# A change to a kernel

A Trainium2 kernel in raw Bass. Each change is traced through the code before it is run; then its result is given, and at the end why.

## The inputs

From the reference program:

~~~python
D_MODEL = 2048
BATCH = 1
SEQ = 256
DEPTH = 2
CHUNK = 64
EPS = 1e-6
M_HEADS = 8
M_DV = D_MODEL // 2 // M_HEADS
M_DK = M_DV // 2
M_CONV = 4
G_HEADS = 4
G_DV = D_MODEL // 2 // G_HEADS
G_DK = G_DV // 2
G_RANK = 16
G_TAU = 16.0
S5_GROUP = 16
S5_GROUPS = D_MODEL // S5_GROUP
S5_STATE = 64
D_FF = ((8 * D_MODEL) // 3 + 127) // 128 * 128
FFN_CONV = 3
M_QK = M_HEADS * M_DK
M_V = M_HEADS * M_DV
G_QK = G_HEADS * G_DK
G_V = G_HEADS * G_DV
SPLITS = (M_QK, M_QK, M_V, M_V, M_HEADS, M_HEADS, G_QK, G_QK, G_V, G_V, G_RANK)
SPLIT_IDX = tuple(np.cumsum(SPLITS)[:-1].tolist())
IN_WIDTH = sum(SPLITS)
MIX_WIDTH = M_V + G_V
N_EVEN = (DEPTH + 1) // 2
N_ODD = DEPTH // 2
kernel_name = "hybrid_mlstm_gla_s5_streaming_encoder"
~~~

The reference program's inputs, by name, type and shape:

~~~text
x: float32 [1, 256, 2048]
norm_mix: float32 [2, 2048]
norm_ffn: float32 [2, 2048]
ffn_w_up: float32 [2, 2048, 11008]
ffn_conv_w: float32 [2, 3, 11008]
ffn_conv_b: float32 [2, 11008]
ffn_w_down: float32 [2, 5504, 2048]
norm_final: float32 [2048]
w_in: float32 [1, 2048, 6176]
m_conv_w: float32 [1, 4, 1024]
m_conv_b: float32 [1, 1024]
m_b_igate: float32 [1, 8]
m_b_fgate: float32 [1, 8]
m_head_norm: float32 [1, 1024]
g_w_gate: float32 [1, 16, 512]
g_b_gate: float32 [1, 512]
g_head_norm: float32 [1, 1024]
w_out: float32 [1, 2048, 2048]
s5_lambda_re: float32 [1, 128, 64]
s5_lambda_im: float32 [1, 128, 64]
s5_log_dt: float32 [1, 128]
s5_b_re: float32 [1, 128, 64, 16]
s5_b_im: float32 [1, 128, 64, 16]
s5_c_re: float32 [1, 128, 16, 64]
s5_c_im: float32 [1, 128, 16, 64]
s5_d: float32 [1, 2048]
s5_w_glu: float32 [1, 2048, 2048]
s5_b_glu: float32 [1, 2048]
~~~

## The kernel

This version passes the check below. Parts that the changes do not touch are left out, as marked.

~~~python
import math
from contextlib import ExitStack, contextmanager
import concourse.bass as bass
from concourse import mybir
P = 128
D = 2048
L = 256
KT = D // P
FF = ((8 * D) // 3 + P - 1) // P * P
FT = FF // P
EPS = 1e-6
M_HEADS, M_DV, M_DK = 8, 128, 64
G_HEADS, G_DV, G_DK, G_RANK, G_TAU = 4, 256, 128, 16, 16.0
HEADS = M_HEADS + G_HEADS
S5_P, S5_N = 16, 64
S5_G = D // S5_P
PAIRS = S5_G // 2
T5 = 8
C5 = L // T5
HALF = KT // 2 * C5
SLOTS = 4
BT = 8
BW = BT * P
RING = 4
LEAD = 2
DOWN_BLOCKS = [8, 7, 7, 7, 7, 7]
IN_TILES = 49
B_IN, B_OUT = 0, 2 * IN_TILES
B_UP0 = B_OUT + 2 * KT
B_DN0 = B_UP0 + 4 * FT
B_GLU = B_DN0 + 6 * KT
B_UP1 = B_GLU + 2 * KT
B_DN1 = B_UP1 + 4 * FT
B_END = B_DN1 + 6 * KT
V_GROUPS, V_BLOCKS = 4, 8
Q_OUT = IN_TILES - KT
Q_UP0 = Q_OUT + KT
Q_DN0 = Q_UP0 + 2 * FT
Q_GLU = Q_DN0 + KT
Q_UP1 = Q_GLU + KT
Q_DN1 = Q_UP1 + 2 * FT
N_UP0 = Q_OUT - 1
N_GLU = N_UP0 + 2 * FT
N_UP1 = N_GLU + KT
COLS = {}
_at = 0
for _name, _n in (("g_mix0", KT), ("g_ffn0", KT), ("g_mix1", KT), ("g_ffn1", KT), ("g_final", KT),
                  ("up0", FT * 8), ("up1", FT * 8), ("mconv", 8 * 5), ("b_i", 1), ("b_f", 1),
                  ("b_g", G_HEADS), ("g_mhead", M_HEADS), ("g_ghead", 2 * G_HEADS), ("s5_d", KT),
                  ("b_glu", KT), ("gqk_scale", 2 * G_HEADS),
# ... lines 51 to 53 left out
NCOLS = _at
class Chain:
    def __init__(self, eng, sem):
        self.eng, self.sem, self.n, self.off = eng, sem, 0, 0
    def __call__(self, ins):
        self.n += 1
        ins.then_inc(self.sem, 1)
        self.eng.wait_ge(self.sem, self.off + self.n)
    @contextmanager
    def loop(self, start, end, per):
        n0 = self.n
        with self.eng.Fori(start, end) as i:
            self.off = per * (i - start)
            yield i
            assert self.n - n0 == per, f"{self.n - n0} steps in the body"
        self.n, self.off = n0 + per * (end - start), 0
def hybrid_encoder(nc, t, out):
    f32, f32r, i32, u32 = mybir.dt.float32, mybir.dt.float32r, mybir.dt.int32, mybir.dt.uint32
    ACT, ALU = mybir.ActivationFunctionType, mybir.AluOpType
    V, A, G, TE = nc.vector, nc.scalar, nc.gpsimd, nc.tensor
    MUL, ADD, SUB, MAX, MIN = ALU.mult, ALU.add, ALU.subtract, ALU.max, ALU.min
    ctx = ExitStack()
    with ctx:
        def sem(name):
            return ctx.enter_context(nc.semaphore(name))
        def sb(name, shape, dt=f32):
            return ctx.enter_context(nc.sbuf_tensor(name, shape, dt))
        s5_pt = nc.dram_tensor("s5_pt", [KT, P, 4 * 2 * P], f32, kind="Internal").ap()
        s5_c = nc.dram_tensor("s5_c", [KT, P, 2 * 4 * P], f32, kind="Internal").ap()
        KROW = 2 * P - S5_P
        s5_k = nc.dram_tensor("s5_k", [KT * P, KROW], f32, kind="Internal").ap()
        u_dram = nc.dram_tensor("u_dram", [P, T5, KT * C5], f32, kind="Internal").ap()
        y_dram = nc.dram_tensor("y_dram", [P, T5, KT * C5], f32, kind="Internal").ap()
# ... lines 87 to 90 left out
        with ExitStack() as phase:
            def ph(name, shape, dt=f32):
                return phase.enter_context(nc.sbuf_tensor(name, shape, dt))
# ... lines 94 to 103 left out
        with ExitStack() as phase:
            t_op = phase.enter_context(nc.sbuf_tensor("t_op", [P, SLOTS, T5, P], f32))
            c_op = phase.enter_context(nc.sbuf_tensor("c_op", [P, SLOTS, T5, P], f32))
# ... lines 107 to 116 left out
        ut = sb("ut", [P, 2, 4, L])
        th = sb("th", [P, 2, L])
        lowt = sb("lowt", [P, 2, L])
        sumt = sb("sumt", [P, 2, L])
        cgv = sb("cgv", [P, 2, L])
        cg, cv = cgv[:, 0, :], cgv[:, 1, :]
        powers = sb("powers", [P, T5 + 1, 2, PAIRS])
        coef = sb("coef", [P, 2, PAIRS])
# ... lines 125 to 135 left out
        with ExitStack() as phase:
            aa = ph("aa", [P, FT, 2, L], f32r)
            ah, al = aa[:, :, 0, :], aa[:, :, 1, :]
        with ExitStack() as phase:
# ... lines 140 to 145 left out
        psum = [ctx.enter_context(nc.psum_tensor(f"bank{i}", [P, 512], f32)) for i in range(8)]
        acc = psum[0:2]
        pb = psum[2:8]
        def col(name, j=0, n=P):
            return par[0:n, COLS[name] + j:COLS[name] + j + 1]
        z6 = cv.rearrange("p (a b) -> p a b", a=4)
        ones_l = ones[:, 0:1].broadcast_to([P, L])
        sq = cgv[:, :, :].rearrange("p a b -> p (a b)")
# ... lines 154 to 158 left out
        dd, rss, rr = rstd[0:HEADS, :], sqt_root[0:HEADS, :], ssq[0:HEADS, :]
        glr = cv[0:G_RANK, :]
        wg = nt[0:G_RANK, 0:2, :].rearrange("p a b -> p (a b)")
        neg_m, exp_m = sqt[0:HEADS, :], ssq[0:M_HEADS, :]
# ... lines 163 to 165 left out
        def group(x, q):
            return x[:, :, 4 * q:4 * q + 4, :].rearrange("p j k c -> p k j c")
        def tiles(x, q):
            return x[:, 4 * q:4 * q + 4, :].rearrange("p k (j c) -> p k j c", j=T5)
        def slot(q):
            return p_op[:, q % 2, :, :, :].rearrange("p m a n -> p (m a n)").rearrange(
                "p (k j c) -> p k j c", k=4, j=T5)
# ... lines 173 to 175 left out
        MAGIC = 1.5 * 2.0 ** 23
# ... lines 177 to 181 left out
        tile_read = sem("tile_read")
        low_done, conv_new = sem("low_done"), sem("conv_new")
        gate_new, glu_new = sem("gate_new"), sem("glu_new")
        consts_ready, masks_ready = sem("consts_ready"), sem("masks_ready")
        act_chain, dve_chain, pool_chain = sem("act_chain"), sem("dve_chain"), sem("pool_chain")
        ssq_ready, norm_sum, norm_root = sem("ssq_ready"), sem("norm_sum"), sem("norm_root")
        u_new, xh_new, xl_new = sem("u_new"), sem("xh_new"), sem("xl_new")
        tanh_done = sem("tanh_done")
        a_new, ah_new, al_new = sem("a_new"), sem("ah_new"), sem("al_new")
        fin_new, out_sem = sem("fin_new"), sem("out_sem")
        s5_kt_new, s5_kt_turned = sem("s5_kt_new"), sem("s5_kt_turned")
# ... lines 193 to 217 left out
        def place(b0, n, j):
            return (b0 + j) % RING, (b0 + j) // RING + 1, n // RING
        def act_split(a, b0, n, i, js):
            for j in js:
                s, first, per = place(b0, n, j)
                a.wait_ge(raw_full[s], 16 * first + 16 * per * i)
                if b0 + j >= RING or not isinstance(i, int):
                    a.wait_ge(block_used, b0 + j - RING + 1 + n * i)
                A.activation(hi[:, s, :], raw[:, s, :], ACT.Copy).then_inc(hi_done, 1)
        def dve_split(v, b0, n, i, js):
            for j in js:
                s, _, _ = place(b0, n, j)
                v.wait_ge(hi_done, b0 + j + 1 + n * i)
                V.tensor_tensor(lo[:, s, :], raw[:, s, :], hi[:, s, :].bitcast(f32),
                                SUB).then_inc(lo_done, 1)
# ... lines 233 to 252 left out
        def low_half(a, q, used, **kw):
            a.wait_ge(block_used, used)
            A.activation(lowt[:, q % 2, :], acc[q % 2][:, L:], ACT.Copy, **kw).then_inc(low_done, 1)
        def joined(v, q, low):
            v.wait_ge(low_done, low)
            return V.tensor_tensor(sumt[:, q % 2, :], acc[q % 2][:, 0:L], lowt[:, q % 2, :], ADD)
        def pool_squares(g, chain, n, q0, new=tile_read):
            g.wait_ge(new, q0 + 1)
            chain(G.tensor_tensor(ssq[:, :], h[:, 0, :], h[:, 0, :], MUL))
            for i in range(1, KT - 1):
                g.wait_ge(new, q0 + 1 + i)
                chain(G.tensor_tensor(sqt[:, :], h[:, i, :], h[:, i, :], MUL))
                chain(G.tensor_tensor(ssq[:, :], ssq[:, :], sqt[:, :], ADD))
            g.wait_ge(new, q0 + KT)
            chain(G.tensor_tensor(sqt[:, :], h[:, KT - 1, :], h[:, KT - 1, :], MUL))
            G.tensor_tensor(ssq[:, :], ssq[:, :], sqt[:, :], ADD).then_inc(ssq_ready, 1)
            g.wait_ge(ssq_ready, n - 1)
        def pe_norm(p, n):
            p.wait_ge(ssq_ready, n - 1)
            TE.matmul(pb[5][:, 0:L], ones[:, :], ssq[:, :], start=True, stop=True).then_inc(norm_sum, 1)
        def act_norm(a, n):
            a.wait_ge(norm_sum, n)
            A.activation(sqt_root[:, :], pb[5][:, 0:L], ACT.Sqrt, bias=col("eps"),
                         scale=1.0 / D).then_inc(norm_root, 1)
        def dve_norm(v, chain, n):
            v.wait_ge(norm_root, n)
            chain(V.reciprocal(rstd[:, :], sqt_root[:, :]))
        def dve_scaled(v, n, gain):
            for q in range(4):
                if q >= 2:
                    v.wait_ge(xl_new, 4 * (n - 1) + q - 1)
                for k in range(4 * q, 4 * q + 4):
                    last = V.scalar_tensor_tensor(ut[:, q % 2, k % 4, :], h[:, k, :], col(gain, k),
                                                  rstd[:, :], MUL, MUL)
                last.then_inc(u_new, 1)
                if q >= 1:
                    dve_low(v, n, q - 1)
            dve_low(v, n, 3)
        def dve_low(v, n, q):
            v.wait_ge(xh_new, 4 * (n - 1) + q + 1)
            V.tensor_tensor(xl[:, 4 * q:4 * q + 4, :], ut[:, q % 2, :, :],
                            xh[:, 4 * q:4 * q + 4, :].bitcast(f32), SUB).then_inc(xl_new, 1)
        def act_high(a, n):
            for q in range(4):
                a.wait_ge(u_new, 4 * (n - 1) + q + 1)
                A.activation(xh[:, 4 * q:4 * q + 4, :], ut[:, q % 2, :, :], ACT.Copy).then_inc(xh_new, 1)
        block = ctx.enter_context(nc.Block())
        @block.sync
        def _(sp):
# ... lines 302 to 306 left out
            def fetch(b0, n, i, j, src, width):
                s, _, _ = place(b0, n, j)
                if b0 + j >= RING or not isinstance(i, int):
                    sp.wait_ge(lo_done, b0 + j - RING + 1 + n * i)
                sp.dma_start(raw[:, s, 0:width], src).then_inc(raw_full[s], 16)
            def fetch_columns(name, b0, blocks, base=0):
                w = t[name]
                for j in range(4):
                    fetch(b0, 4, 0, j, w[base + j, :, :], BW)
                with sp.Fori(1, blocks // 4) as i:
                    for j in range(4):
                        fetch(b0, 4, i, j, w[base + 4 * i + j, :, :], BW)
            def fetch_down(name, b0, before=None, start=0):
                w = t[name]
                def pair(i):
                    for m in range(2):
                        if before is not None:
                            before(i, m)
                        k = 0
                        for j, nk in enumerate(DOWN_BLOCKS):
                            fetch(b0, 12, i, 6 * m + j, w[2 * i + m, :, k * P:(k + nk) * P], nk * P)
                            k += nk
# ... lines 329 to 332 left out
            def load_bc(i, s):
                kt = 2 * i + s
                if isinstance(i, int):
                    sp.wait_ge(x_free, 1)
                else:
                    sp.wait_ge(s5_kt_new, kt - 1)
                    sp.wait_ge(s5_pt_new, kt - 1)
                for part, name in enumerate(("s5_b", "s5_c")):
                    sp.dma_start(bc_in[:, s, part, :, :, :].rearrange("p m a n -> p (m a n)"),
                                 t[name][:, bass.ds(kt * 4 * 2 * S5_P, 4 * 2 * S5_P)]).then_inc(bc_full[s], 16)
# ... lines 343 to 345 left out
            fetch_columns("w_out", B_OUT, 2 * KT)
            fetch_columns("up0", B_UP0, 4 * FT)
            fetch_down("down0", B_DN0, before=load_bc, start=1)
            w = t["glu"]
# ... lines 350 to 353 left out
            def load_p(i, s, wait):
                kt = SLOTS * i + s
                if wait:
                    sp.wait_ge(x_done, kt - SLOTS + 1)
                sp.dma_start(p_op[:, s, :, :, :].rearrange("p m a n -> p (m a n)"),
                             s5_pt[kt, :, :]).then_inc(p_full[s], 16)
            def load_c(i, s, wait):
                kt = SLOTS * i + s
                if wait:
                    sp.wait_ge(y_done, kt - SLOTS + 1)
                for part in range(2):
                    for two in range(2):
                        sp.dma_start(c_op[S5_N * part:S5_N * (part + 1), s, two::2, :],
                                     s5_c[kt, S5_N * two:S5_N * (two + 1), 4 * P * part:4 * P * (part + 1)]
                                     .rearrange("p (m n) -> p m n", m=4)).then_inc(c_full[s], 16)
            def load_t(i, s, wait):
                kt = SLOTS * i + s
                if wait:
                    sp.wait_ge(t_done, kt - SLOTS + 1)
                for r in range(T5):
                    sp.dma_start(t_op[S5_P * r:S5_P * (r + 1), s, :, :],
                                 s5_k[bass.ds(kt * P, P), S5_P * r:S5_P * r + P]
                                 .rearrange("(g p) n -> p g n", p=S5_P)).then_inc(t_full[s], 16)
# ... lines 377 to 414 left out
            with sp.Fori(1, KT // 2) as i:
                for j in range(4):
                    fetch(B_GLU, 4, i, j, w[4 * i + j, :, :], BW)
            fetch_columns("up1", B_UP1, 4 * FT)
            fetch_down("down1", B_DN1)
            for q in range(4):
# ... lines 421 to 424 left out
        def _(g):
# ... lines 426 to 432 left out
            TWO_PI = (6.28125, 1.9350051879882812e-3, 3.0199157663e-7)
# ... lines 434 to 443 left out
            HALVINGS = 8
            chain(G.tensor_scalar(z5[:, 6:8, :], z5[:, 6:8, :], 2.0 ** -HALVINGS, None, MUL))
            def cmul(o, x, y, tmp=(12, 13)):
                G.tensor_tensor(o[0], x[0], y[0], MUL)
                G.tensor_tensor(z(tmp[0]), x[1], y[1], MUL)
                G.tensor_tensor(o[1], x[0], y[1], MUL)
                chain(G.tensor_tensor(z(tmp[1]), x[1], y[0], MUL))
                G.tensor_tensor(o[0], o[0], z(tmp[0]), SUB)
                chain(G.tensor_tensor(o[1], o[1], z(tmp[1]), ADD))
# ... lines 453 to 510 left out
            def input_powers(i, s):
                kt = 2 * i + s
                g.wait_ge(s5_b_new, kt + 1)
                for part in range(2):
# ... lines 515 to 524 left out
                    else:
                        ins.then_inc(s5_pt_new, 1)
                        g.wait_ge(s5_pt_new, kt + 1)
            with chain.loop(0, KT // 2, 6) as i:
                input_powers(i, 0)
                input_powers(i, 1)
# ... lines 531 to 534 left out
        def _(a):
# ... lines 536 to 551 left out
            with a.Fori(0, 4) as i:
                for m in range(2):
                    act_split(a, B_IN + 4, 4, i, range(2 * m, 2 * m + 2))
                    low_half(a, 1 + m, B_IN + 4 + 2 * m + 4 * i,
                             scale=par[:, bass.ds(COLS["gqk_scale"] + 2 * i + m, 1)])
            def tanh_of_conv(i, m):
                a.wait_ge(conv_new, 1 + m + 2 * i)
                A.activation(th[:, m, :], cg[:, :], ACT.Tanh, scale=0.5).then_inc(tanh_done, 1)
            def conv_tile(i, m):
                act_split(a, B_IN + 20, 4, i, range(2 * m, 2 * m + 2))
                if m == 1:
                    tanh_of_conv(i, 0)
                elif not isinstance(i, int):
                    tanh_of_conv(i - 1, 1)
                low_half(a, 9 + m, B_IN + 20 + 2 * m + 4 * i)
            conv_tile(0, 0)
            conv_tile(0, 1)
            with a.Fori(1, 4) as i:
                conv_tile(i, 0)
                conv_tile(i, 1)
            tanh_of_conv(3, 1)
            a.wait_ge(rows_new, 1)
            A.activation(exp_m, rows[:, 4, :], ACT.Exp, scale=-1.0).then_inc(em_new, 1)
            for i in range(8):
                act_split(a, B_IN + 36, 4, i, range(2))
                a.wait_ge(gla_x, i + 1)
                A.activation(xk[:, i % 2, :, :], xk[:, i % 2, :, :], ACT.Exp,
                             scale=1.0 / G_TAU).then_inc(gla_e, 1)
                act_split(a, B_IN + 36, 4, i, range(2, 4))
                if i % 2 == 1:
                    g = i // 2
                    a.wait_ge(block_used, B_IN + 34 + V_BLOCKS * (g + 1))
                    A.activation(vals[:, 1, 4 * P * g:4 * P * (g + 1)], (pb[5] if g % 2 == 0 else acc[1])[:, :],
                                 ACT.Copy).then_inc(v_copied, 1)
            def numerators(m):
                a.wait_ge(num_done, m + 1)
                if m >= 1:
                    a.wait_ge(rows_done, m)
                if m < M_HEADS:
                    A.activation(nt[:, m, :], pb[4][:, 0:L], ACT.Copy)
                    A.activation(sq[:, 0:L], pb[4][:, 0:L], ACT.Square).then_inc(num_read, 1)
                else:
                    x = 2 * m - M_HEADS
                    A.activation(nt[:, x:x + 2, :], pb[4][:, :].rearrange("p (a b) -> p a b", a=2), ACT.Copy)
                    A.activation(sq, pb[4][:, :], ACT.Square).then_inc(num_read, 1)
            for k in range(16):
                b = B_IN + 68 + 2 * k
                act_split(a, b, 4, 0, range(2))
                if 0 <= k - 5:
                    numerators(k - 5)
                m = k - 3
                if 0 <= m < M_HEADS:
                    a.wait_ge(xe_new, m + 1)
                    A.activation(xe[:, m % 2, :, :], xe[:, m % 2, :, :], ACT.Exp).then_inc(e_new, 1)
                low_half(a, 17 + k, b)
                if k >= 2:
                    a.wait_ge(gate_new, k - 1)
                a.wait_ge(tile_read, 18 + k)
                A.activation(th[:, k % 2, :], sumt[:, (17 + k) % 2, :], ACT.Tanh,
                             scale=0.5).then_inc(tanh_done, 1)
            numerators(HEADS - 1)
            a.wait_ge(dd_new, 1)
            A.activation(rss, rss, ACT.Sqrt, bias=col("eps", n=HEADS),
                         scale=col("inv_dv", n=HEADS)).then_inc(root_rows, 1)
            for k in range(KT):
                a.wait_ge(mix_new, k + 1)
                A.activation(xh[:, k, :], ut[:, 0, k % 4, :], ACT.Copy).then_inc(mixh_new, 1)
            with a.Fori(0, KT // 2) as i:
                act_split(a, B_OUT + LEAD, 4, i, range(4))
            def ffn(b_up, b_dn, q_up, n, layer):
                act_norm(a, n)
                act_high(a, 2 + layer)
                def high(i):
                    a.wait_ge(a_new, layer * FT + i + 1)
                    A.activation(ah[:, bass.ds(i, 1), :], th[:, 1:2, :], ACT.Copy).then_inc(ah_new, 1)
                def up_pair(i, first):
                    act_split(a, b_up + LEAD, 4, i, range(0, 2))
                    if not first:
                        high(i - 1)
                    low_half(a, q_up, b_up + 2 + 4 * i)
                    act_split(a, b_up + LEAD, 4, i, range(2, 4))
                    a.wait_ge(conv_new, 8 + 2 * layer * FT + 1 + 2 * i)
                    A.activation(th[:, 0, :], cg[:, :], ACT.Tanh, scale=0.5).then_inc(tanh_done, 1)
                    low_half(a, q_up + 1, b_up + 4 + 4 * i)
                up_pair(0, True)
                with a.Fori(1, FT) as i:
                    up_pair(i, False)
                high(FT - 1)
                if layer == 0:
                    for i in range(2):
                        down_and_store(i, 0)
                        down_and_store(i, 1)
                    with a.Fori(2, KT // 2) as i:
                        down_and_store(i, 0)
                        down_and_store(i, 1)
                    store_c(KT // 2 - 1, 1)
                    store_pt_k(KT // 2 - 1, 0)
                    store_pt_k(KT // 2 - 1, 1)
                else:
                    with a.Fori(0, KT // 2 - 1) as i:
                        act_split(a, b_dn + LEAD, 12, i, range(12))
                    act_split(a, b_dn + LEAD, 12, KT // 2 - 1, range(12 - LEAD))
            def store_c(i, s):
                kt = 2 * i + s
                a.wait_ge(s5_kt_new, kt + 1)
                a.dma_start(s5_c[kt, :, :].rearrange("p (m n) -> p m n", m=8),
                            cp[:, s, :, :, S5_P:].rearrange("p a m n -> p (a m) n")).then_inc(s5_dma_c[s], 16)
            def store_pt_k(i, s):
                kt = 2 * i + s
                a.wait_ge(s5_kt_turned, kt + 1)
                if not (isinstance(i, int) and kt == 0):
                    a.wait_ge(s5_dma_pt, 16 * kt)
                    a.wait_ge(s5_dma_k, 16 * kt)
                A.activation(pt_t[:, 0:512], pb[0][:, :], ACT.Copy)
                A.activation(pt_t[:, 512:1024], pb[1][:, :], ACT.Copy)
                A.activation(k_pad[:, P - S5_P:], pb[2][:, 0:P], ACT.Copy).then_inc(s5_p_out, 1)
                a.wait_ge(s5_p_out, kt + 1)
                a.dma_start(s5_pt[kt, :, :], pt_t[:, :]).then_inc(s5_dma_pt, 16)
                a.dma_start(s5_k[bass.ds(kt * P, P), :], k_pad[:, :]).then_inc(s5_dma_k, 16)
            def down_and_store(i, m):
                act_split(a, B_DN0 + LEAD, 12, i, range(6 * m, 6 * m + 3))
                if not (isinstance(i, int) and 2 * i + m == 0):
                    store_c(*((i - 1, 1) if m == 0 else (i, 0)))
                act_split(a, B_DN0 + LEAD, 12, i, range(6 * m + 3, 6 * m + 6))
                if not (isinstance(i, int) and i == 0):
                    store_pt_k(i - 1, m)
            ffn(B_UP0, B_DN0, Q_UP0, 2, 0)
            act_norm(a, 3)
            def uk_copy(i, s, wait):
                kt = 2 * i + s
                if wait:
                    a.wait_ge(x_done, kt - 1)
                A.activation(uk[:, s], uu[:, :, kt, :], ACT.Copy).then_inc(uk_new, 1)
            a.wait_ge(u_in[0], 16 * T5)
            for s in range(2):
                uk_copy(0, s, False)
            with a.Fori(1, KT // 4) as i:
                for s in range(2):
                    uk_copy(i, s, True)
            a.wait_ge(u_in[1], 16 * T5)
            with a.Fori(KT // 4, KT // 2) as i:
                for s in range(2):
                    uk_copy(i, s, True)
            def own_steps_in(i, s, wait):
                kt = 2 * i + s
                if wait:
                    a.wait_ge(t_done, kt - 1)
                A.activation(uk[:, s], uu[:, :, kt, :], ACT.Copy).then_inc(ut_new, 1)
            def own_steps_out(i, s):
                kt = 2 * i + s
                a.wait_ge(t_done, kt + 1)
                for two in range(2):
                    last = A.activation(ys[:, two::2, kt, :],
                                        pb[2 * s + two][:, 0:P].rearrange("p (m c) -> p m c", m=4), ACT.Copy)
                last.then_inc(t_read, 1)
            a.wait_ge(x_done, KT)
            own_steps_in(0, 0, False)
            own_steps_in(0, 1, False)
            own_steps_out(0, 0)
            with a.Fori(1, KT // 2) as i:
                own_steps_in(i, 0, True)
                own_steps_out(i - 1, 1)
                own_steps_in(i, 1, True)
                own_steps_out(i, 0)
            own_steps_out(KT // 2 - 1, 1)
            def xk_copy(i, s, wait):
                kt = 2 * i + s
                if wait:
                    a.wait_ge(y_done, kt - 1)
                for part in range(2):
                    for two in range(2):
                        last = A.activation(xk5[S5_N * part:S5_N * (part + 1), s, :, two, :],
                                            xs[S5_N * two:S5_N * (two + 1), part, bass.ds(4 * kt, 4), 0:C5],
                                            ACT.Copy)
                last.then_inc(xk_new, 1)
            a.wait_ge(x_scanned, 1)
            def gelu_tanh(q):
                a.wait_ge(gl_t, q + 1)
                A.activation(slot(q), slot(q), ACT.Tanh, scale=math.sqrt(2 / math.pi)).then_inc(gl_th, 1)
            def gelu_high(q):
                a.wait_ge(yg_new, q + 1)
                A.activation(tiles(xh, q), group(ys, q), ACT.Copy).then_inc(glh_new, 1)
# ... lines 734 to 744 left out
            with a.Fori(0, KT // 2) as i:
                for m in range(2):
                    act_split(a, B_GLU + LEAD, 4, i, range(2 * m, 2 * m + 2))
                    low_half(a, Q_GLU + m, B_GLU + 2 * m + 2 + 4 * i)
                    a.wait_ge(tile_read, Q_GLU + 1 + m + 2 * i)
                    A.activation(th[:, m, :], sumt[:, (Q_GLU + m) % 2, :], ACT.Tanh, scale=0.25,
                                 bias=hb_glu[:, bass.ds(2 * i + m, 1)]).then_inc(tanh_done, 1)
            ffn(B_UP1, B_DN1, Q_UP1, 4, 1)
            act_norm(a, 5)
        @block.vector
        def _(v):
# ... lines 756 to 809 left out
            def conv(q, low, used, o, base, taps):
                joined(v, q, low).then_inc(tile_read, 1)
                v.wait_ge(tile_read, used)
                x = sumt[:, q % 2, :]
                chain(V.tensor_scalar(o[:, :], x, par[:, bass.ds(base + taps - 1, 1)],
                                      par[:, bass.ds(base + taps, 1)], MUL, ADD))
                for d in range(1, taps):
                    ins = V.scalar_tensor_tensor(o[:, d:L], x[:, 0:L - d],
                                                 par[:, bass.ds(base + taps - 1 - d, 1)], o[:, d:L],
                                                 MUL, ADD)
                    if d < taps - 1:
                        chain(ins)
                ins.then_inc(conv_new, 1)
            def silu(i, m):
                v.wait_ge(tanh_done, 1 + m + 2 * i)
                chain(V.scalar_tensor_tensor(mqk[:, bass.ds(2 * i + m, 1), :], th[:, m:m + 1, :], 1.0,
                                             cgv[:, 0:1, :], ADD, MUL))
            def conv_tile(i, m):
                dve_split(v, B_IN + 20, 4, i, range(2 * m, 2 * m + 2))
                if m == 1:
                    silu(i, 0)
                elif not isinstance(i, int):
                    silu(i - 1, 1)
                conv(9 + m, 9 + m + 2 * i, 10 + m + 2 * i, cg, COLS["mconv"] + 5 * (2 * i + m), 4)
            conv_tile(0, 0)
            conv_tile(0, 1)
            with chain.loop(1, 4, 2 * 4) as i:
                conv_tile(i, 0)
                conv_tile(i, 1)
            silu(3, 1)
            def value_half(g):
                v.wait_ge(block_used, B_IN + 34 + V_BLOCKS * (g + 1))
                banks = pb[4:6] if g % 2 == 0 else acc
                V.tensor_scalar(vals[:, 0, 4 * P * g:4 * P * (g + 1)], banks[0][:, :], 1.0, None,
                                MUL).then_inc(v_staged, 1)
            V.memset(at[:, :, :, :], 0.0)
            def gla_scale(m):
                s, n = m % 2, P >> m
                v.wait_ge(gla_e, m + 1)
                xv = xk[:, s, :, :].rearrange("p h (j a w) -> p (h j) a w", a=2, w=n)
                qv = gqk[:, 0:4, :].rearrange("p h (j a w) -> p (h j) a w", a=2, w=n)
                kv = gqk[:, 4:8, :].rearrange("p h (j a w) -> p (h j) a w", a=2, w=n)
                V.tensor_tensor(xv[:, :, 0, :], xv[:, :, 0, :], kv[:, :, 0, :], MUL)
                V.tensor_tensor(xv[:, :, 1, :], xv[:, :, 1, :], qv[:, :, 1, :], MUL).then_inc(gla_qk, 1)
# ... lines 854 to 871 left out
                if i == 0:
                    v.wait_ge(a_turned, 1)
                    V.tensor_scalar(a_t[:, :, :], pb[3][:, 0:2 * M_HEADS].rearrange("p (a b) -> p a b", a=2),
                                    1.0, None, MUL).then_inc(a_t_new, 1)
                gla_scale(i)
                dve_split(v, B_IN + 36, 4, i, range(2, 4))
                if i >= 2:
                    gla_copy(i - 2)
                if i % 2 == 1:
                    value_half(i // 2)
            def exponents(m):
                s = m % 2
                v.wait_ge(nm_bc, m + 1)
                V.tensor_scalar(xe[:, s, 0:2, :].rearrange("p a t -> p (a t)"), pb[s][:, 0:L],
                                a_t[:, 0, m:m + 1], 0.0, ADD, MIN)
                V.tensor_scalar(xe[:, s, 2, :], pb[s][:, P:L], a_t[:, 1, m:m + 1], 0.0, ADD,
                                MIN).then_inc(xe_new, 1)
            def weights(m):
                s = m % 2
                v.wait_ge(e_masked, m + 1)
                v.wait_ge(s_done, m + 1)
                if m >= 2:
                    v.wait_ge(num_done, m - 1)
                V.scalar_tensor_tensor(st[:, s, :, :].rearrange("p a t -> p (a t)"), pb[2 + s][:, 0:384],
                                       M_DK ** -0.5 / 4, xe[:, s, :, :].rearrange("p a t -> p (a t)"),
                                       MUL, MUL).then_inc(st_new, 1)
            for k in range(16):
                dve_split(v, B_IN + 68 + 2 * k, 4, 0, range(2))
                if k < 3:
                    gla_copy(6 + k)
                if 0 <= k - 3 < M_HEADS:
                    exponents(k - 3)
                if 0 <= k - 4 < M_HEADS:
                    weights(k - 4)
                joined(v, 17 + k, 17 + k).then_inc(tile_read, 1)
                v.wait_ge(tanh_done, 8 + 1 + k)
                if k < M_HEADS:
                    V.tensor_scalar(gates[:, k, :], th[:, k % 2, :], 1.0, None, ADD).then_inc(gate_new, 1)
                else:
                    V.scalar_tensor_tensor(gates[:, k, :], th[:, k % 2, :], 1.0, sumt[:, (17 + k) % 2, :],
                                           ADD, MUL).then_inc(gate_new, 1)
            chain(V.memset(dd, 1.0))
            v.wait_ge(rows_done, HEADS)
            v.wait_ge(em_new, 1)
            chain(V.tensor_scalar(dd[0:M_HEADS, :], pb[5][0:M_HEADS, 0:L], 1.0, None, MUL))
            chain(V.scalar_tensor_tensor(dd[0:M_HEADS, :], dd[0:M_HEADS, :], -1.0, dd[0:M_HEADS, :], MUL, MAX))
            chain(V.tensor_tensor(dd[0:M_HEADS, :], dd[0:M_HEADS, :], exp_m, MAX))
            chain(V.reciprocal(dd, dd))
            chain(V.tensor_tensor(rss, pb[5][0:HEADS, L:], dd, MUL))
            V.tensor_tensor(rss, rss, dd, MUL).then_inc(dd_new, 1)
            v.wait_ge(root_rows, 1)
            chain(V.reciprocal(rss, rss))
            V.tensor_tensor(rr, rss, dd, MUL).then_inc(rr_new, 1)
            def mix_low(k):
                v.wait_ge(mixh_new, k + 1)
                V.tensor_tensor(xl[:, k, :], ut[:, 0, k % 4, :], xh[:, k, :].bitcast(f32), SUB).then_inc(mixl_new, 1)
            for k in range(KT):
                v.wait_ge(rr_bc, k + 1)
                gain = col("g_mhead", k) if k < M_HEADS else col("g_ghead", k - M_HEADS)
                chain(V.scalar_tensor_tensor(ut[:, 1, k % 4, :], nt[:, k, :], gain, pb[k % 2][:, 0:L], MUL, MUL))
                V.scalar_tensor_tensor(ut[:, 0, k % 4, :], ut[:, 1, k % 4, :], 0.5, gates[:, k, :],
                                       MUL, MUL).then_inc(mix_new, 1)
                if k >= 1:
                    mix_low(k - 1)
            mix_low(KT - 1)
            def residual_tile(i, m, q0, used):
                v.wait_ge(block_used, used)
                chain(V.tensor_tensor(h[:, 2 * i + m, :], acc[(q0 + m) % 2][:, 0:L], h[:, 2 * i + m, :], ADD))
                V.tensor_tensor(h[:, 2 * i + m, :], acc[(q0 + m) % 2][:, L:], h[:, 2 * i + m, :],
                                ADD).then_inc(tile_read, 1)
            with chain.loop(0, KT // 2, 2) as i:
                for m in range(2):
                    dve_split(v, B_OUT + LEAD, 4, i, range(2 * m, 2 * m + 2))
                    residual_tile(i, m, Q_OUT, B_OUT + 2 * m + 2 + 4 * i)
            def ffn(b_up, b_dn, q_up, q_dn, n, layer, gain):
                dve_norm(v, chain, n)
                dve_scaled(v, 2 + layer, gain)
                n_up = (N_UP0, N_UP1)[layer]
                def product(i):
                    v.wait_ge(tanh_done, 24 + layer * (FT + KT) + 1 + i)
                    chain(V.scalar_tensor_tensor(cg[:, :], th[:, 0, :], 1.0, cg[:, :], ADD, MUL))
                    V.scalar_tensor_tensor(th[:, 1, :], cg[:, :], 0.5, cv[:, :], MUL, MUL).then_inc(a_new, 1)
                def low(i):
                    v.wait_ge(ah_new, layer * FT + 1 + i)
                    V.tensor_tensor(al[:, bass.ds(i, 1), :], th[:, 1:2, :],
                                    ah[:, bass.ds(i, 1), :].bitcast(f32), SUB).then_inc(al_new, 1)
                def up_pair(i, first):
                    dve_split(v, b_up + LEAD, 4, i, range(0, 2))
                    if not first:
                        product(i - 1)
                        v.wait_ge(a_new, layer * FT + i)
                    conv(q_up, n_up + 1 + 2 * i, q_up + 1 + 2 * i, cg, COLS[f"up{layer}"] + 8 * i, 3)
                    dve_split(v, b_up + LEAD, 4, i, range(2, 4))
                    if not first:
                        low(i - 1)
                    conv(q_up + 1, n_up + 2 + 2 * i, q_up + 2 + 2 * i, cv, COLS[f"up{layer}"] + 4 + 8 * i, 3)
                up_pair(0, True)
                with chain.loop(1, FT, 5) as i:
                    up_pair(i, False)
                product(FT - 1)
                low(FT - 1)
                if layer == 0:
                    down_and_form(0, 0)
                    down_and_form(0, 1)
                    with chain.loop(1, KT // 2, 12) as i:
                        down_and_form(i, 0)
                        down_and_form(i, 1)
                else:
                    def down(i, js):
                        for m in range(2):
                            dve_split(v, b_dn + LEAD, 12, i, js[m])
                            residual_tile(i, m, q_dn, b_dn + 6 * m + 6 + 12 * i)
                    with chain.loop(0, KT // 2 - 1, 2) as i:
                        down(i, (range(6), range(6, 12)))
                    down(KT // 2 - 1, (range(6), range(6, 12 - LEAD)))
            def cmul_powers(o, x0, y0, x1, y1, s, signal=None):
                o = o.rearrange("p m (r c) -> p m r c", c=S5_P)
                w = pq_cp[:, :, :, :].rearrange("p a m (r c) -> p a m r c", c=S5_P)
                for d, x, y in ((0, x0, y0), (1, x1, y1)):
                    last = V.tensor_tensor(
                        w[:, d], x.unsqueeze(2).broadcast_to([P, 4, T5 + 1, S5_P]),
                        pw[:, s, :, :, y].unsqueeze(3).broadcast_to([P, 4, T5 + 1, S5_P]), MUL)
                chain(last)
                ins = V.tensor_tensor(o, w[:, 0], w[:, 1], SUB)
                if signal is None:
                    chain(ins)
                else:
                    ins.then_inc(signal, 1)
            def down_and_form(i, s):
                kt = 2 * i + s
                first = isinstance(i, int)
                dve_split(v, B_DN0 + LEAD, 12, i, range(6 * s, 6 * s + 1))
                v.wait_ge(bc_full[s], 32 * i + 32)
                if not first:
                    v.wait_ge(s5_kt_turned, kt - 1)
                    v.wait_ge(s5_dma_c[s], 16 * i)
                if not (first and s == 0):
                    v.wait_ge(s5_pt_new, kt)
                    v.wait_ge(s5_kt_new, kt)
                pairs = bass.ds(4 * kt, 4)
                chain(V.tensor_scalar(pw[:, s, :, :, :].rearrange("p m r a -> p r a m"),
                                      powers[:, :, :, pairs], 1.0, None, MUL))
                br, bi = bc_in[:, s, 0, :, 0, :], bc_in[:, s, 0, :, 1, :]
                cr, ci = bc_in[:, s, 1, :, 0, :], bc_in[:, s, 1, :, 1, :]
                fr = coef[:, 0, pairs].unsqueeze(2).broadcast_to([P, 4, S5_P])
                fi = coef[:, 1, pairs].unsqueeze(2).broadcast_to([P, 4, S5_P])
                w = [pq_cp[:, x % 2, :, S5_P * (x // 2):S5_P * (x // 2 + 1)] for x in range(4)]
                for o, x, y in zip(w, (br, bi, br, bi), (fr, fi, fi, fr)):
                    last = V.tensor_tensor(o, x, y, MUL)
                chain(last)
                V.tensor_scalar(cneg[:, :, :], cr, -1.0, None, MUL)
                for two in range(2):
                    rows2 = slice(S5_N * two, S5_N * (two + 1))
                    for part in range(2):
                        V.tensor_tensor(bd[rows2, s, :, part, S5_P * two:S5_P * (two + 1)],
                                        w[2 * part][rows2], w[2 * part + 1][rows2], ADD if part else SUB)
                V.tensor_tensor(bbar[:, :, 0, :], w[0], w[1], SUB)
                V.tensor_tensor(bbar[:, :, 1, :], w[2], w[3], ADD).then_inc(s5_b_new, 1)
                dve_split(v, B_DN0 + LEAD, 12, i, range(6 * s + 1, 6 * s + 3))
                v.wait_ge(s5_b_new, kt + 1)
                cmul_powers(cp[:, s, 0, :, :], cr, 0, ci, 1, s)
                dve_split(v, B_DN0 + LEAD, 12, i, range(6 * s + 3, 6 * s + 5))
                cmul_powers(cp[:, s, 1, :, :], cneg[:, :, :], 1, ci, 0, s, s5_kt_new)
                dve_split(v, B_DN0 + LEAD, 12, i, range(6 * s + 5, 6 * s + 6))
                residual_tile(i, s, Q_DN0, B_DN0 + 6 * s + 6 + 12 * i)
            ffn(B_UP0, B_DN0, Q_UP0, Q_DN0, 2, 0, "g_ffn0")
            dve_norm(v, chain, 3)
            for k in range(KT):
                ins = V.scalar_tensor_tensor(us[:, :, k, :].rearrange("p j c -> p c j"),
                                             h[:, k, :].rearrange("p (c j) -> p c j", j=T5), col("g_mix1", k),
                                             rstd[:, :].rearrange("p (c j) -> p c j", j=T5), MUL, MUL)
                if k % 8 == 7:
                    ins.then_inc(us_ready, 1)
            V.tensor_scalar(hb_glu[:, :], par[:, COLS["b_glu"]:COLS["b_glu"] + KT], 0.5, None, MUL)
            V.memset(xs[:, :, :, 0], 0.0)
            with v.Fori(0, KT // 2) as i:
                for s in range(2):
                    kt = 2 * i + s
# ... lines 1050 to 1082 left out
            def outputs(q):
                for kt in range(4 * q, 4 * q + 4):
                    v.wait_ge(y_done, kt + 1)
                    for two in range(2):
                        y = ys[:, two::2, kt, :]
                        ins = V.tensor_tensor(y, pb[2 * (kt % 2) + two][:, 0:P].rearrange(
                            "p (m c) -> p m c", m=4), y, ADD)
                    ins.then_inc(y_read, 1)
            def gelu_in(q):
                y, w = group(uu, q), slot(q)
                v.wait_ge(ys_in[q], 16 * T5)
                for k in range(4 * q, 4 * q + 4):
                    ins = V.scalar_tensor_tensor(uu[:, :, k, :], us[:, :, k, :], col("s5_d", k),
                                                 uu[:, :, k, :], MUL, ADD)
                chain(ins)
                if q >= 2:
                    v.wait_ge(yg_new, q - 1)
                chain(V.tensor_tensor(w, y, y, MUL))
                chain(V.tensor_scalar(w, w, 0.044715, 1.0, MUL, ADD))
                V.tensor_tensor(w, w, y, MUL).then_inc(gl_t, 1)
            def gelu_out(q):
                v.wait_ge(gl_th, q + 1)
                for k in range(4 * q, 4 * q + 4):
                    ins = V.scalar_tensor_tensor(ys[:, :, k, :], slot(q)[:, k % 4], 1.0, uu[:, :, k, :],
                                                 ADD, MUL)
                ins.then_inc(yg_new, 1)
            def gelu_low(q):
                v.wait_ge(glh_new, q + 1)
                V.tensor_tensor(tiles(xl, q), group(ys, q), tiles(xh, q).bitcast(f32),
                                SUB).then_inc(gll_new, 1)
# ... lines 1113 to 1127 left out
            gelu_low(3)
            with chain.loop(0, KT // 2, 2) as i:
                for m in range(2):
                    dve_split(v, B_GLU + LEAD, 4, i, range(2 * m, 2 * m + 2))
                    joined(v, Q_GLU + m, N_GLU + 1 + m + 2 * i).then_inc(tile_read, 1)
                    v.wait_ge(tanh_done, 24 + FT + 1 + m + 2 * i)
                    kt = 2 * i + m
                    chain(V.scalar_tensor_tensor(cg[:, :].rearrange("p (j c) -> p j c", j=T5),
                                                 th[:, m, :].rearrange("p (j c) -> p j c", j=T5), 1.0,
                                                 ys[:, :, kt, :], ADD, MUL))
                    hv = h[:, kt, :].rearrange("p (c j) -> p j c", j=T5)
                    V.scalar_tensor_tensor(hv, cg[:, :].rearrange("p (j c) -> p j c", j=T5), 0.25, hv,
                                           MUL, ADD).then_inc(glu_new, 1)
            ffn(B_UP1, B_DN1, Q_UP1, Q_DN1, 4, 1, "g_ffn1")
# ... lines 1142 to 1147 left out
        def _(p):
# ... lines 1149 to 1155 left out
            def u_ready(n):
                return lambda k: p.wait_ge(xl_new, 4 * (n - 1) + -(-k // 4))
# ... lines 1158 to 1174 left out
            def pairs_of_tiles(b0, q0, n, x2, ready):
                with p.Fori(0, n) as i:
                    for m in range(2):
                        pe_tile(p, b0, 4, i, 2 * m, q0 + m, 2 * i, two, x2, ready)
# ... lines 1179 to 1229 left out
            def scores(m):
                s = m % 2
                r = slice(M_DK * (m % 2), M_DK * (m % 2) + M_DK)
                if m == 0:
                    p.wait_ge(gla_copied, 9)
                if m >= 2:
                    p.wait_ge(st_new, m - 1)
                TE.matmul(pb[s][:, 0:L], ident[0:HEADS, m:m + 1].broadcast_to([HEADS, P]), neg_m,
                          start=True, stop=True).then_inc(nm_bc, 1)
                TE.matmul(pb[2 + s][:, 0:L], mqk[r, 4 + m // 2, 0:P], mqk[r, m // 2, :], start=True, stop=True)
                TE.matmul(pb[2 + s][:, L:L + P], mqk[r, 4 + m // 2, P:L], mqk[r, m // 2, P:L],
                          start=True, stop=True).then_inc(s_done, 1)
            def select(m):
                return strip[:, HEADS - 1 - m:2 * HEADS - 1 - m]
            def squares(m):
                p.wait_ge(num_read, m + 1)
                for e in range(1 if m < M_HEADS else 2):
                    last = TE.matmul(pb[5][0:HEADS, L:], select(m), sq[:, e * L:(e + 1) * L], start=False,
                                     stop=m == HEADS - 1 and e == 1, skip_group_check=True)
                last.then_inc(rows_done, 1)
# ... lines 1250 to 1265 left out
            def gla_head(m):
                squares(M_HEADS + m - 1)
                for e in range(2):
                    vs = slice((M_HEADS + 2 * m + e) * P, (M_HEADS + 2 * m + e + 1) * P)
                    TE.matmul(pb[4][:, e * L:(e + 1) * L], vals[:, 0, vs],
                              at[:, m, 0:2, :].rearrange("p a t -> p (a t)"), start=True, stop=True)
                    last = TE.matmul(pb[4][:, e * L + P:(e + 1) * L], vals[:, 1, vs], at[:, m, 2, :],
                                     start=False, stop=True, skip_group_check=True)
                last.then_inc(num_done, 1)
# ... lines 1275 to 1294 left out
            pairs_of_tiles(B_OUT, Q_OUT, KT // 2, xx, lambda k: p.wait_ge(mixl_new, k))
            def ffn(b_up, b_dn, q_up, q_dn, n, layer):
                pe_norm(p, n)
                pairs_of_tiles(b_up, q_up, FT, xx, u_ready(2 + layer))
                def down(i, m):
                    pe_tile(p, b_dn, 12, i, 6 * m, q_dn + m, 2 * i, DOWN_BLOCKS, aa,
                            lambda k: p.wait_ge(al_new, layer * FT + k))
                if layer == 1:
                    with p.Fori(0, KT // 2) as i:
                        down(i, 0)
# ... lines 1305 to 1350 left out
            def own_steps(i, s, wait):
                kt = SLOTS * i + s
                p.wait_ge(t_full[s], 16 * T5 * i + 16 * T5)
                p.wait_ge(ut_new, kt + 1)
                if wait:
                    p.wait_ge(t_read, kt - 1)
                for g in range(T5):
                    last = TE.matmul(pb[2 * (s % 2) + g % 2][:, g // 2 * C5:(g // 2 + 1) * C5],
                                     t_op[:, s, g, :], uk[:, s % 2, g, :], start=True, stop=True)
                last.then_inc(t_done, 1)
# ... lines 1361 to 1367 left out
            def chunk_outputs(i, s, wait):
                kt = SLOTS * i + s
                p.wait_ge(c_full[s], 64 * i + 64)
                p.wait_ge(xk_new, kt + 1)
                if wait:
                    p.wait_ge(y_read, kt - 1)
                for g in range(T5):
                    last = TE.matmul(pb[2 * (s % 2) + g % 2][:, g // 2 * C5:(g // 2 + 1) * C5],
                                     c_op[:, s, g, :], xk5[:, s % 2, g // 2, g % 2, :], start=True, stop=True)
                last.then_inc(y_done, 1)
# ... lines 1378 to 1385 left out
def _blocks(w, columns):
    import numpy as np
    k, n = w.shape
    w = w.reshape(k // (BT * P), BT, P, columns, P).transpose(3, 0, 2, 1, 4)
    return np.ascontiguousarray(w).reshape(columns * (k // (BT * P)), P, BW)
def _channels(x):
    import numpy as np
    return np.moveaxis(x.reshape(*x.shape[:-1], -1, P), -1, 0)
def lay_out(inp):
# ... lines 1395 to 1410 left out
    for n in range(2):
        up = f["ffn_w_up"][n].reshape(D, 2, FT, P).transpose(0, 2, 1, 3).reshape(D, 2 * FT * P)
        arrays[f"up{n}"] = _blocks(up, 2 * FT)
        down = f["ffn_w_down"][n].reshape(FT, P, KT, P).transpose(2, 1, 0, 3)
        arrays[f"down{n}"] = np.ascontiguousarray(down).reshape(KT, P, FT * P)
    par = np.zeros((P, NCOLS), z)
    def put(name, x):
        x = x.reshape(x.shape[0], -1)
        par[0:x.shape[0], COLS[name]:COLS[name] + x.shape[1]] = x
# ... lines 1420 to 1424 left out
    for n in range(2):
        taps = np.concatenate([f["ffn_conv_w"][n], f["ffn_conv_b"][n][None]])
        put(f"up{n}", taps.reshape(4, 2, FT, P).transpose(3, 2, 1, 0))
    taps = np.concatenate([f["m_conv_w"][0], f["m_conv_b"][0][None]])
    put("mconv", taps.reshape(5, 8, P).transpose(2, 1, 0))
# ... lines 1430 to 1438 left out
    def states(x):
        return np.ascontiguousarray(x.reshape(PAIRS, 2 * S5_N, *x.shape[2:]).swapaxes(0, 1))
# ... lines 1441 to 1447 left out
def kernel(**inputs):
# ... lines 1449 to 1454 left out
    t = {k: nc.dram_tensor(f"in_{k}", v.shape, _mybir.dt.from_np(v.dtype), kind="ExternalInput").ap()
         for k, v in arrays.items()}
    out = nc.dram_tensor("out", (P, KT, L), _mybir.dt.float32, kind="ExternalOutput").ap()
# ... lines 1458 to 1462 left out
~~~

## The check

Each version is built for the chip and then run in the instruction-level simulator with its race detector on. The run must end, and the outputs must be finite and agree with the reference within bounds. A version can fail by a data race, a semaphore race, a deadlock, NaN or inf, wrong values, a read of memory that it has not written, or a refusal by the build. The simulator fills memory that was never written with NaN and refuses most reads of bytes that still belong to an earlier tile. The race detector takes semaphore waits and drains, with what follows from them, as order. Queue order serves between TensorE's matmuls and transposes, except in the row-tile case below; on another engine it does not order a compute instruction's write after an earlier compute instruction's read, whatever the distance. It also counts as data races, when nothing orders them, two engines on one PSUM bank and 32-partition quadrant, reads included; two matmuls from different row tiles of one tiling mode into one bank and quadrant; and two Pool instructions in which different Q7 cores both read or both write the same 16 partitions, the cores being counted from each operand's start partition. A wait on an engine's compute instruction covers its earlier compute instructions. Most reads of SBUF or PSUM bytes last written under another tensor's name are refused, padding included.

## Change 1, to the kernel above

~~~diff
--- before.py
+++ after.py
@@ -631,7 +631,7 @@
                     low_half(a, q_up, b_up + 2 + 4 * i)
                     act_split(a, b_up + LEAD, 4, i, range(2, 4))
                     a.wait_ge(conv_new, 8 + 2 * layer * FT + 1 + 2 * i)
-                    A.activation(th[:, 0, :], cg[:, :], ACT.Tanh, scale=0.5).then_inc(tanh_done, 1)
+                    A.activation(th[:, 0, :], cg[:, :], ACT.Silu).then_inc(tanh_done, 1)
                     low_half(a, q_up + 1, b_up + 4 + 4 * i)
                 up_pair(0, True)
                 with a.Fori(1, FT) as i:
@@ -949,8 +949,7 @@
                 n_up = (N_UP0, N_UP1)[layer]
                 def product(i):
                     v.wait_ge(tanh_done, 24 + layer * (FT + KT) + 1 + i)
-                    chain(V.scalar_tensor_tensor(cg[:, :], th[:, 0, :], 1.0, cg[:, :], ADD, MUL))
-                    V.scalar_tensor_tensor(th[:, 1, :], cg[:, :], 0.5, cv[:, :], MUL, MUL).then_inc(a_new, 1)
+                    V.tensor_tensor(th[:, 1, :], th[:, 0, :], cv[:, :], MUL).then_inc(a_new, 1)
                 def low(i):
                     v.wait_ge(ah_new, layer * FT + 1 + i)
                     V.tensor_tensor(al[:, bass.ds(i, 1), :], th[:, 1:2, :],
@@ -966,7 +965,7 @@
                         low(i - 1)
                     conv(q_up + 1, n_up + 2 + 2 * i, q_up + 2 + 2 * i, cv, COLS[f"up{layer}"] + 4 + 8 * i, 3)
                 up_pair(0, True)
-                with chain.loop(1, FT, 5) as i:
+                with chain.loop(1, FT, 4) as i:
                     up_pair(i, False)
                 product(FT - 1)
                 low(FT - 1)
~~~

### Trace

1. The diff by hunk:
   - ACT `up_pair`: `A.activation(th[:, 0, :], cg[:, :], ACT.Tanh, scale=0.5)` becomes `ACT.Silu` without a scale. It still reads `cg`, writes `th[:, 0, :]` and adds 1 to `tanh_done`.
   - DVE `product`: a chained update of `cg` (with its `dve_chain` increment and wait) and a second instruction become one `V.tensor_tensor(th[:, 1, :], th[:, 0, :], cv[:, :], MUL)` that adds 1 to `a_new`.
   - DVE loop: `chain.loop(1, FT, 5)` becomes 4.

2. Value of hunk 1. The old result was (tanh(cg/2) + 1)·cg·0.5·cv, which equals silu(cg)·cv. The new result is Silu(cg)·cv, the same function. The Trainium skill's ScalarE page lists Silu among the activation functions, and all operands are fp32 SBUF of [128, 256]. No wrong value arises from the algebra.

3. Does the count of 4 hold? One `conv` with taps 3 chains the `tensor_scalar` and d=1, and leaves d=2 unchained (`if d < taps - 1`), so 2 steps. Two convs give 4, and `product` now gives 0. The assert in `loop` sees 4 == 4. FT = 43, so the loop adds 42·4 = 168 and the offsets agree.

4. Is `cg` overwritten before Silu reads it? Silu of tile i waits `conv_new` at 8+2·layer·FT+1+2i, the increment of the cg conv of tile i. The next write of `cg` is the conv in `up_pair(i+1)`, after `product(i)` has waited `tanh_done` for tile i. The write follows the read.

5. Is `th[:, 0, :]` overwritten before `product(i)` reads it? Silu(i+1) waits for the cg conv of i+1, which stands after `product(i)` and after `v.wait_ge(a_new, layer * FT + i)` with the trip's index. The conv's increment therefore follows the read.

6. Is `th[:, 1, :]` overwritten too early? ACT's `high(i-1)` precedes Silu(i), so `tanh_done` covers it. DVE's `low(i-1)` precedes the cv conv of `up_pair(i)`, whose chained steps are waited on and cover it. Ordered.

7. Who orders `cv` before the new instruction reads it? The cv conv's last instruction is d=2: `V.scalar_tensor_tensor(o[:, d:L], ...)`, writing `cv[:, 2:256]` and followed only by `ins.then_inc(conv_new, 1)`. No wait of DVE on that increment is printed. Formerly `product` first ran `chain(...)` on `cg`; the wait inside that chain covered every earlier DVE instruction, d=2 included, before `cv` was read. The removed line carried that wait.

8. Does the wait on `tanh_done` replace it? At layer 0, tile 0, `product(0)` waits 24+0+1 = 25. Silu(0) waits `conv_new` ≥ 8+0+1 = 9, the cg increment; the cv increment makes 10. Silu(0) thus needs nothing from the cv conv. In fact the cv conv's `joined` waits `low_done`, which ACT issues after Silu, so `tanh_done` is already met when the cv conv starts.

9. Middle trip, i=20: between the cv conv of tile 20 and `product(20)` stand two `dve_split` instructions in `up_pair(21)`, waiting `hi_done` at b_up+2+84+1 and +2. ACT's splits for these wait `block_used` and `raw_full` for slots four blocks back; the printed `lo_done` threshold in `fetch` concerns blocks issued before the cv conv. The `tile_read` wait in `conv` covers `joined`, which precedes d=2. None of these printed waits comes after d=2. `pe_tile` is partly left out, but `hi_done` here needs blocks already split earlier, so nothing there waits on d=2 as printed.

10. Last trip, i=42: `up_pair(42)` ends with the cv conv, and `product(FT - 1)` follows with no DVE instruction in between. Its wait is 24+42+1 = 67 at layer 0, met by Silu(42), which waited `conv_new` ≥ 8+1+84 = 93; the cv conv raises it to 94. So d=2 writes `cv[:, 2:256]` and the next instruction reads `cv` with nothing between. The Trainium skill's VectorE page says the per-op DRAIN does not make a same-engine read-after-write safe, and gives a stale tail for consecutive ops.

11. Remaining places: `low` waits `ah_new`, which follows `a_new`; the overwrite of `cv` by the next cv conv follows the `a_new` wait. `a_new` still rises once per tile. No semaphore count changes apart from `dve_chain`, so no deadlock appears.

12. The ranked finding: an unordered write then read of `cv` on DVE, certain on every schedule at `product(FT - 1)` of each layer, and also present at the other trips. Forecast: the race detector reports a data race on `cv`.

Verdict before the run: it fails with a data race (chance of passing: 6 in 100).

### Result

The version failed with a data race.

~~~text
RaceCondition: Single-core race (core 0)
READ(cgv) without proper synchronization with prior op WRITE(cgv) which is DVE instruction #474, but this READ is only synchronized with DVE instructions through #473.
Prior Instruction I-4089 : DVE TensorScalarPtr wait:S[dve_chain]>=109 out=[dt.float32@cgv_set+258:[[512, 128], [1, 254]]] in=[dt.float32@sumt_set:[[512, 128], [1, 254]], dt.float32@par_set+84:[[873, 128], [1, 1]], dt.float32@cgv_set+258:[[512, 128], [1, 254]]] op0=AluOpType.mult reverse0=False op1=AluOpType.add reverse1=False apply_transpose=False is_tensor_scalar_addr=False is_scalar_tensor_tensor=True is_tensor_tensor_scan=False negate_second_output=False  update:S[conv_new]++1
Current Instruction I-4108 : DVE TensorTensor wait:S[tanh_done]>=R[DVE_tmp_4105] out=[dt.float32@th_set+256:[[512, 128], [1, 256]]] in=[dt.float32@th_set:[[512, 128], [1, 256]], dt.float32@cgv_set+256:[[512, 128], [1, 256]]] op=AluOpType.mult  update:S[a_new]++1
~~~

## Trying a fix

Steps 7 and 12 found it. The WRITE is tile 0's cv conv at d=2: `par_set+84` is base 80+4 and `cgv_set+258` is `cv[:, 2:]`. The READ is `product(0)`'s `cv` operand; its `tanh_done` wait follows only the cg conv, leaving #474 uncovered.

~~~diff
--- before.py
+++ after.py
@@ -950,4 +950,5 @@
                 def product(i):
                     v.wait_ge(tanh_done, 24 + layer * (FT + KT) + 1 + i)
+                    v.wait_ge(conv_new, 8 + 2 * layer * FT + 2 + 2 * i)
                     V.tensor_tensor(th[:, 1, :], th[:, 0, :], cv[:, :], MUL).then_inc(a_new, 1)
                 def low(i):
~~~

The eight earlier convs and two per tile make `conv_new` 10+2i after tile i's cv conv at layer 0, and 2·FT more at layer 1. DVE has issued exactly that many at `product(i)`, so the wait ends and covers d=2, at `product(FT - 1)` too. The next increment follows this wait, and `dve_chain` stays at 4 steps a trip. What remains is a hidden fault, chiefly whether `ACT.Silu` agrees with the reference within bounds. Chance of passing: 88 in 100.

The patched version passed the check.

The patched version passed, so Silu's values agree within the check's bounds; it was not run on a chip. The patch cures the fault: the added wait counts the `cv` conv's own last increment. It adds no order beyond what the read of `cv` needs and keeps the whole change. Since `product` is shared, the one line serves both layers and the peeled `product(FT - 1)`; no other printed place needs mending.

## Why change 1 failed

The check's rule decides it: a Vector read needs a wait or a drain that covers the earlier Vector write, and queue order gives none. Before the change the wait inside the removed `chain(...)` covered the `cv` conv. The Trainium skill's VectorE page agrees that DRAIN is no such order, but its stale cases are a `[P,1]` statistic and a tail copy, and one intervening instruction removes them. Harm on a chip from this full-tile read is unclear.

The trace in hindsight. Steps 7 and 8 decided it. Step 9 has two false phrases about the waits. For "`raw_full` for slots four blocks back", `16 * first + 16 * per * i` counts the load of the block itself; only `block_used` looks four blocks back. For "`hi_done` here needs blocks already split earlier", the counts b_up+87 and b_up+88 are those of the very blocks that ACT splits in `up_pair(21)`. Neither changes the finding, since those splits need no wait on d=2. Step 9 also calls `pe_tile` partly left out, but its whole body is left out and only calls of it are printed; for tile 0 the message settles that doubt.

To carry over. When a chained instruction is removed from a Vector sequence, check which earlier unchained accesses its wait was covering, and whether each later access that conflicts with one of them is still ordered after it by a wait or a drain.
